# Two-layer encoder with attention, mLSTM and Fourier branches plus gated feed-forward

A Trainium2 kernel in raw Bass, and a series of changes to it. Each change is traced through the code, then its result is given.

`plan_stages` lays out a list of stages, and PE, ACT and DVE each walk that list in their own instruction stream. Weight chunks pass through two slots and products through PSUM banks 0 and 1: PE waits for `lo_done` and `acc_read` before a chunk and raises `w_used` after it, and DVE copies the bank out and raises `acc_read`. Chunks queued by `queued_proj` and `mix` are dealt by `between` to steps of other stages, and each of these three engines handles them in its own `filled(st, idx)`. For a mix chunk DVE's `filled` does only `mix_gate` at once and keeps the chunk in `open_mix`; `mix_branch`, which raises `acc_read`, comes at the next fill, or at once for the last of the eight chunks where that is the stage's last fill. Group k counts as read when `acc_read` is k + 3, so `st.at.G + 2` means that every earlier group has been read.

## The inputs

The reference program's inputs, by name, type and shape:

~~~text
x: float32 [1, 512, 1024]
norm_mix_g: float32 [2, 1024]
w_in: float32 [2, 1024, 8976]
mlstm_gate_bias: float32 [2, 4, 4]
qk_norm_g: float32 [2, 2, 64]
mlstm_norm_g: float32 [2, 512]
diff_lambda: float32 [2, 4, 64]
diff_norm_g: float32 [2, 128]
rel_bias: float32 [32, 4]
w_branch: float32 [2, 4, 512, 1024]
w_out: float32 [2, 1024, 1024]
norm_ffn_g: float32 [2, 1024]
w_up: float32 [2, 1024, 5632]
conv_w: float32 [2, 3, 2816]
conv_b: float32 [2, 2816]
w_down: float32 [2, 2816, 1024]
final_norm_g: float32 [1024]
norm_g_2: float32 [2, 4, 1024]
rel_bias_2: float32 [32, 8]
w_in_even_2: float32 [1, 1024, 3072]
w_out_even_2: float32 [1, 1024, 1024]
w_sc_2: float32 [1, 3, 512]
w_in_odd_2: float32 [1, 1024, 2560]
w_out_odd_2: float32 [1, 1024, 1024]
w_cc_2: float32 [1, 31, 512]
b_cc_2: float32 [1, 512]
ln_cc_g_2: float32 [1, 512]
ln_cc_b_2: float32 [1, 512]
w_up_2: float32 [2, 1024, 5632]
w_ffn_conv_2: float32 [2, 3, 2816]
b_ffn_conv_2: float32 [2, 2816]
w_down_2: float32 [2, 2816, 1024]
~~~

## The kernel

This version passes the check below. Parts that the changes do not touch are left out, as marked.

~~~python
from contextlib import ExitStack
import numpy as np
import concourse.bass as bass
from concourse import mybir
F32 = mybir.dt.float32
F32R = mybir.dt.float32r
ALU = mybir.AluOpType
ACT = mybir.ActivationFunctionType
AX_X = mybir.AxisListType.X
P = 128
S = 512
NT = S // P
D_MODEL = 1024
KT = D_MODEL // P
DEPTH = 2
EPS = 1e-6
HEAD_DIM = 64
WIDTH = 512
BT = WIDTH // P
D_FF = 2816
FT = D_FF // P
N_BRANCHES = 4
MLSTM_HEADS = 4
DIFF_HEADS = 4
DIL_HEADS = 8
REL_BUCKETS = 32
CC_TAPS = 31
NEG = -1e30
FAR = 3e38
DIFF_BUCKET_STARTS = [8, 12, 16, 23, 32, 46, 64, 91]
DIL_BUCKET_STARTS = [16, 22, 30, 40, 54, 73, 99, 134, 182, 246, 332, 450]
DIL_PAIRS = ((128, 1), (512, 4), (2048, 16))
DIFF_VEC = 2 * S - 1
DIL_VEC = S + P - 1
PAD = 544
# ... lines 36 to 51 left out
COLS, N_COLS = column_plan()
# ... lines 53 to 59 left out
    def copy(self):
        c = Counts()
        c.g, c.G, c.square, c.added, c.summed = self.g, self.G, self.square, self.added, self.summed
        c.stat, c.norm, c.vt, c.unit, c.head, c.group = self.stat, self.norm, self.vt, self.unit, self.head, self.group
        c.y, c.mix, c.merged, c.ffn, c.rope = self.y, self.mix, self.merged, self.ffn, self.rope
        c.fourier, c.table, c.dft, c.gates, c.ln = self.fourier, self.table, self.dft, self.gates, self.ln
        c.u, c.x = self.u, self.x
        return c
# ... lines 68 to 81 left out
D_QK, D_V = range(0, 8), range(24, 28)
C_QK, C_V, C_O, C_GATES = range(28, 36), range(36, 40), range(24, 28), 40
B_Q, B_K, B_V = range(36, 40), 42, 43
A_IN = range(28, 32)
SECOND_QKV = range(24, 36)
GATE_B, GATE_C, XA = range(0, 4), range(4, 8), range(36, 40)
def plan_stages():
    stages = []
    n = Counts()
    def add(kind, **what):
        st = Stage(kind, n.copy(), **what)
        stages.append(st)
        return st
    queue = []
    def weights(kind, src, chunks, blocks, groups, first=0, **what):
        assert not queue
        st = add(kind, src=src, chunks=chunks, blocks=blocks, first=first, **what)
        n.g += chunks
        n.G += groups
        return st
    def queued(kind, src, chunks, blocks, first, **what):
# ... lines 103 to 105 left out
        queue.extend((st, c) for c in range(chunks))
    def between(st, steps):
        for step in steps:
            st.fill.setdefault(step, []).append(queue.pop(0))
            n.g += 1
            n.G += 1
    def refreshed(split, on_pe=False):
        n.square += KT
        n.summed += KT if on_pe else 0
# ... lines 115 to 120 left out
    def queued_proj(src, first, dst):
        queued("proj", src, len(dst), KT, first, dst=dst)
    def normed(what, tiles, l, fill=()):
        st = add("normed", what=what, tiles=tiles, layer=l)
        n.norm += len(tiles)
        between(st, fill)
    def vprep(tiles, fresh=True):
        add("vprep", tiles=tiles, fresh=fresh)
        n.vt += len(tiles)
    def units(what, heads, per_group, l=0, fill=0, over=None, taps=0):
        st = add("units", what=what, heads=heads, per_group=per_group, layer=l, taps=taps)
        n.unit += heads * NT
        n.head += heads
        n.group += heads // per_group
        between(st, [k * (over or heads * NT) // fill for k in range(fill)])
    def post(tiles, second=False, second_y=False, fill=()):
        st = add("post", tiles=tiles, second=second, second_y=second_y)
        n.y += len(tiles)
        between(st, fill)
    def mix(l, b, plan=weights):
        what = dict(first=b * KT, first_branch=b == 0, last_branch=b == N_BRANCHES - 1, second_y=b == 1)
        if plan == weights:
            weights("mix", f"w_mix{l}", KT, KT + BT, KT, **what)
        else:
            queued("mix", f"w_mix{l}", KT, KT + BT, **what)
        n.mix += KT
        n.merged += KT if b == N_BRANCHES - 1 else 0
# ... lines 148 to 152 left out
    for l in range(DEPTH):
# ... lines 154 to 160 left out
        n.table += 1
        proj(w_in, 8, D_V)
        vprep(D_V)
        queued_proj(w_in, 12, [C_GATES, *C_V, *C_O, *C_QK])
        units("diff", DIFF_HEADS, 1, l, fill=11)
        vprep(C_V, fresh=False)
        normed("diff", D_QK[:4], l, fill=range(4))
        gates = add("gates", layer=l)
        n.gates += 1
        between(gates, [0, 0])
        post(D_QK[:4])
        queued_proj(w_in, 29, [*B_Q, B_K, B_V])
        mix(l, 0, queued)
        units("mlstm", MLSTM_HEADS, 1, l, fill=8)
        normed("mlstm", C_QK[:4], l, fill=[0, 2])
        post(C_QK[:4], second_y=True, fill=[0])
        normed("qk", [*B_Q, B_K], l, fill=[0, 2])
        rope = add("rope", tiles=[*B_Q, B_K])
        n.rope += 5
        between(rope, [1])
        vprep([B_V], fresh=False)
        mix(l, 1, queued)
        queued_proj(w_in, 35, A_IN)
        units("gqa", 8, 2, l, fill=12)
        add("dft")
        n.dft += 1
        post(B_Q)
        mix(l, 2)
        add("fourier")
        n.fourier += 4
# ... lines 191 to 193 left out
        refreshed(True)
        up(f"w_up{l}", f"conv_w{l}", f"conv_b{l}", False)
        last = l == DEPTH - 1
        weights("down", f"w_down{l}", 2 * KT, FT // 2, KT, gain=None if last else f"norm_mix{l + 1}",
# ... lines 198 to 248 left out
class Steps:
    def __init__(self, eng, sem):
        self.eng, self.sem, self.count = eng, sem, 0
    def did(self, ins):
        ins.then_inc(self.sem, 1)
        self.count = self.count + 1
    def settle(self, back=0):
        self.eng.wait_ge(self.sem, self.count - back)
def wait(eng, sem, value):
    if not isinstance(value, int) or value > 0:
        eng.wait_ge(sem, value)
def build_program(nc, dram, out):
# ... lines 261 to 271 left out
    TILE = S * 4
    with ctx:
# ... lines 274 to 279 left out
        W_BLOCKS = KT + BT
# ... lines 281 to 325 left out
        EPS_C, QG, DG, LAM, LSUM, LEXP, DSUM = 0, 1, 3, 5, 7, 11, 15
# ... lines 327 to 337 left out
        diff_scratch = nc.dram_tensor("diff_scratch", [DIFF_HEADS, P, 2 * S], F32).ap()
        dil_scratch = nc.dram_tensor("dil_scratch", [DIL_HEADS, P, 640], F32).ap()
        bank = [ctx.enter_context(nc.psum_tensor(f"bank{i}", [P, S], F32)) for i in range(8)]
        GATE, SMALL, TP, PV, SUM = 2, 3, 6, 7, 7
        def sem(name):
            return ctx.enter_context(nc.semaphore(name))
# ... lines 344 to 420 left out
        ALL_CONSTS = 16 * len(const_list)
        def col(name, k, tap=0, per=0):
            first = COLS[name][0] + tap * per
            return cols[:, bass.ds(first + k, 1)]
        def head_rows(j):
            return slice(HEAD_DIM * (j % 2), HEAD_DIM * (j % 2) + HEAD_DIM)
        def unit_place(st, idx):
            return idx // NT, idx % NT
# ... lines 429 to 436 left out
        CAUSAL = ("dilated", "stick")
# ... lines 438 to 471 left out
        def _(pe):
# ... lines 473 to 486 left out
            def chunk(st, c, par, xs, ready=None):
                g, slot, acc = st.at.g + c, (st.at.g + par) % 2, bank[(st.at.G + par) % 2]
                pe.wait_ge(lo_done, g + 3)
                pe.wait_ge(acc_read, st.at.G + c + 1)
                products(acc[:], slot, 0, xs, True, True, ready).then_inc(w_used, 1)
            def one_per_chunk(st, xs, ready):
                chunk(st, 0, 0, xs, ready)
                each(pe, st.chunks, lambda c, par: chunk(st, c, par, xs), first=1)
            def mix_chunk(st, c, par, ready=None):
# ... lines 496 to 498 left out
                products(bank[GATE][:], slot, 0, us, True, True).then_inc(gate_done, 1)
                pe.wait_ge(acc_read, st.at.G + c + 1)
                products(bank[(st.at.G + par) % 2][:], slot, KT, ys2 if st.second_y else ys, True, True,
                         ready).then_inc(w_used, 1)
            def filled(st, idx):
                for f, c in st.fill.get(idx, ()):
                    if f.kind == "proj":
                        chunk(f, c, c % 2, us)
                    else:
                        mix_chunk(f, c, c % 2, (y_ready, f.at.y - BT) if c == 0 else None)
# ... lines 509 to 517 left out
            def do_norm(st):
                if st.final:
                    return
                if st.kind == "refresh":
                    pe.wait_ge(x_in[0], 48)
                wait(pe, std_ready, st.at.stat)
                for k in range(KT):
                    pe.wait_ge(sq_done, st.at.square + k + 1)
                    pe.matmul(bank[SUM][:], ones[:], wk[:, k % 2, :], start=k == 0, stop=k == KT - 1).then_inc(sq_summed, 1)
            def do_stat(st):
                if st.on_pe:
                    return
                pe.wait_ge(ss_added, st.at.added + 2)
                wait(pe, std_ready, st.at.stat)
                pe.matmul(bank[SUM][:], ones[:], wk[:, 4, :], start=True, stop=True).then_inc(ss_summed, 1)
            def do_proj(st):
                one_per_chunk(st, us, (u_ready, st.at.u - KT))
# ... lines 535 to 544 left out
            def do_down(st):
                hs = tiles(h_hi, h_lo, FT)
                half = FT // 2
                def body(m, par, first=False):
                    acc = bank[(st.at.G + par) % 2]
                    pe.wait_ge(acc_read, st.at.G + m + 1)
                    for j in range(2):
                        slot = (st.at.g + j) % 2
                        pe.wait_ge(lo_done, st.at.g + 2 * m + j + 3)
                        products(acc[:], slot, 0, hs[half * j:half * (j + 1)], j == 0, j == 1,
                                 (h_ready, st.at.ffn - FT + half * j) if first else None).then_inc(w_used, 1)
                body(0, 0, True)
                each(pe, KT, body, first=1)
            def do_normed(st):
                sums = {"qk": pair_ones, "mlstm": ones, "diff": ones}[st.what]
                for i in range(len(st.tiles)):
                    q = st.at.norm + i
                    pe.wait_ge(n_sq, q + 1)
                    wait(pe, n_std, q - 1)
                    pe.matmul(bank[SMALL + i % 2][:], sums[:], wk[:, i % 2, :], start=True, stop=True).then_inc(n_sum, 1)
                    filled(st, i)
                pe.wait_ge(n_std, st.at.norm + len(st.tiles))
            def do_rope(st):
                pe.wait_ge(n_done, st.at.norm)
                for i, t in enumerate(st.tiles):
                    wait(pe, rope_done, st.at.rope + i - 1)
                    pe.matmul(bank[SMALL + i % 2][:], rot[:], proj[:, t, :], start=True, stop=True).then_inc(rot_done, 1)
                    filled(st, i)
                pe.wait_ge(rope_done, st.at.rope + len(st.tiles))
            def do_vprep(st):
                if st.fresh:
                    pe.wait_ge(acc_read, st.at.G + 2)
                for i, v in enumerate(st.tiles):
                    wait(pe, v_copied, st.at.vt + i - 1)
                    for t in range(NT):
                        mm = pe.transpose(bank[SMALL + i % 2][:, t * P:(t + 1) * P],
                                          proj[:, v, t * P:(t + 1) * P], ident[:])
                    mm.then_inc(vt_done, 1)
                pe.wait_ge(v_copied, st.at.vt + len(st.tiles))
            def do_gates(st):
                pe.wait_ge(g_biased, st.at.gates + 1)
                pe.matmul(bank[SMALL][0:HEAD_DIM, :], shift[:], proj[:, C_GATES, :], start=True, stop=True).then_inc(g_moved, 1)
                filled(st, 0)
                pe.wait_ge(g_scan, st.at.gates + 1)
                for t in range(NT):
                    mm = pe.transpose(bank[SMALL + 1][:, t * HEAD_DIM:(t + 1) * HEAD_DIM],
                                      decay[0:HEAD_DIM, t * P:(t + 1) * P], ident[0:HEAD_DIM, 0:HEAD_DIM])
                mm.then_inc(g_turned, 1)
                pe.wait_ge(g_copied, st.at.gates + 1)
            def do_units(st):
                what, total = st.what, st.heads * NT
                def cast(idx):
                    j, i = unit_place(st, idx)
                    if i == 0:
                        wait(pe, pre_ready, st.at.unit + idx)
                        for d in range(2):
                            row = ident[0:HEAD_DIM, 32 * d + j:32 * d + j + 1].to_broadcast([HEAD_DIM, P])
                            mm = pe.matmul(bank[SMALL + 1 + d][:], row, c_rows[0:HEAD_DIM, :], start=True, stop=True)
                        mm.then_inc(cast_done, 1)
                def scores(idx):
                    j, i = unit_place(st, idx)
                    n = st.at.unit + idx
                    qt, kt, rows, _ = qkv_tiles(what, j)
                    at = slice(i * P, (i + 1) * P)
                    if what == "mlstm":
                        wait(pe, probs_ready, n)
                        mm = pe.matmul(bank[SMALL][:], proj[:, qt, at], proj[:, kt, :], start=True, stop=True)
                    elif what == "diff":
                        wait(pe, pre_ready, n - 1)
                        for m in range(2):
                            rows = head_rows(m)
                            mm = pe.matmul(bank[2 + 2 * (n % 2) + m][:], proj[rows, qt, at], proj[rows, kt, :],
                                           start=True, stop=True)
                    else:
                        wait(pe, exp_done if what == "gqa" else pre_ready, n - 1)
                        w = (i + 1) * P if what in CAUSAL else S
                        mm = pe.matmul(bank[SMALL + n % 2][:, 0:w], proj[rows, qt, at], proj[rows, kt, 0:w],
                                       start=True, stop=True)
                    mm.then_inc(scores_ready, 1)
                def turn(idx):
                    j, i = unit_place(st, idx)
                    n = st.at.unit + idx
                    pe.wait_ge(probs_ready, n + 1)
                    wait(pe, pt_copied, n)
                    for t in range(i + 1 if what in CAUSAL else NT):
                        mm = pe.transpose(bank[TP][:, t * P:(t + 1) * P], wk[:, 4 + n % 2, t * P:(t + 1) * P], ident[:])
                    mm.then_inc(tp_done, 1)
                def mixed(j):
                    pe.wait_ge(pt_copied, st.at.unit + (j + 1) * NT)
                    group = st.at.group + j // st.per_group
                    if j % st.per_group == 0:
                        wait(pe, pv_read, group)
                    *_, at = qkv_tiles(what, j)
                    rows = head_rows(j) if st.per_group == 2 else slice(0, P)
                    for t in range(NT):
                        lo = t * P if what in CAUSAL else 0
                        mm = pe.matmul(bank[PV][rows, lo:S], v_tok[:, t, at], probs_t[:, t, lo:S],
                                       start=t == 0, stop=t == NT - 1)
                    mm.then_inc(pv_done, 1)
                if what == "mlstm":
                    pe.wait_ge(g_scan, st.at.gates)
                    cast(0)
                    scores(0)
                else:
                    scores(0)
                    scores(1)
                for idx in range(total + 1):
                    if what == "mlstm":
                        if idx + 1 < total:
                            cast(idx + 1)
                        filled(st, idx)
                        if idx + 1 < total:
                            scores(idx + 1)
                    else:
                        if idx + 2 < total:
                            scores(idx + 2)
                        filled(st, idx)
                    if idx < total:
                        turn(idx)
                    if idx >= 1 and idx % NT == 0:
                        mixed(idx // NT - 1)
            def do_post(st):
                for k in range(len(st.tiles)):
                    filled(st, k)
            def do_fourier(st):
                pe.wait_ge(acc_read, st.at.G + 2)
                pe.wait_ge(dft_in, 16 * st.at.dft)
                def features(f):
                    wait(pe, pq_copied, 2 * (st.at.fourier + f))
                    for t in range(NT):
                        mm = pe.matmul(bank[SMALL + t // 2][:, (t % 2) * 2 * P:(t % 2 + 1) * 2 * P],
# ... lines 676 to 678 left out
                def tokens(f):
                    pe.wait_ge(pq_copied, 2 * (st.at.fourier + f + 1))
                    wait(pe, y_ready, st.at.y + f)
                    for t in range(NT):
                        for part in range(2):
# ... lines 684 to 707 left out
        def _(act):
# ... lines 709 to 721 left out
            def steps(st, body, per=1):
                pairs = (st.chunks - 2) // (2 * per)
                if pairs > 0:
                    with act.Fori(0, pairs) as i:
                        for k in range(2):
                            body(2 * i + k, k, True)
                for c in range(2 * pairs, st.chunks // per):
                    body(c, c % 2, False)
            def tile(t, k):
                return t[:, k, :]
            def split_u(k, gain):
                act.activation(tile(u_hi, k), tile(x, k), ACT.Copy, scale=col(gain, k)).then_inc(u_hi_done, 1)
            def tanh(st, c, par):
                gate = padded[:, par, 0:S]
                act.wait_ge(gate_ready, st.at.mix + c + 2)
                act.activation(gate, gate, ACT.Tanh, scale=0.5).then_inc(tanh_done, 1)
            def filled(st, idx):
                for f, c in st.fill.get(idx, ()):
                    if f.kind == "mix":
                        tanh(f, c, c % 2)
                    ahead(f, c, c % 2, False)
# ... lines 743 to 778 left out
            def do_table(st):
                act.wait_ge(bias_out, 32)
                wait(act, w_used, st.first + 2 if st.first else 0)
                heads, width, scratch, table = ((DIFF_HEADS, 2 * S - P, diff_scratch, diff_table) if st.what == "diff"
                                                else (DIL_HEADS, S, dil_scratch, dil_table))
# ... lines 784 to 796 left out
            def residual(st, c, par):
                act.wait_ge(acc_read, st.at.G + c + 3)
                act.wait_ge(ss_added, st.at.added + c + 1)
                src = x if st.residual else out_out if st.kind == "out" else down_out
# ... lines 801 to 817 left out
                    ahead(st, 2 * f, 0, looped)
                    act.wait_ge(conv_done, st.at.ffn + f + 1)
                    act.activation(wk[:, par, :], wk[:, par, :], gelu).then_inc(act_done, 1)
                    ahead(st, 2 * f + 1, 1, looped)
                    act.wait_ge(hidden_ready, st.at.ffn + f + 1)
                    act.activation(tile(h_hi, f), wk[:, 4 + par, :], ACT.Copy).then_inc(h_hi_done, 1)
                steps(st, body, 2)
            def do_normed(st):
                dim = HEAD_DIM if st.what == "qk" else P
                act.wait_ge(pv_read, st.at.group)
                wait(act, tp_done, st.at.unit)
                if st.what == "mlstm":
                    for h in range(MLSTM_HEADS):
                        act.activation(proj[:, C_O[h], :], proj[:, C_O[h], :], ACT.Sigmoid).then_inc(o_gate, 1)
                def square(i):
                    act.activation(wk[:, i % 2, :], proj[:, st.tiles[i], :], ACT.Square).then_inc(n_sq, 1)
                square(0)
                square(1)
                for i in range(len(st.tiles)):
                    q = st.at.norm + i
                    act.wait_ge(n_sum, q + 1)
                    if i >= 2:
                        act.wait_ge(n_done, q - 1)
                    act.activation(wk[:, 2 + i % 2, :], bank[SMALL + i % 2][:], ACT.Sqrt, scale=1.0 / dim,
                                   bias=small[:, EPS_C:EPS_C + 1]).then_inc(n_std, 1)
                    if i + 2 < len(st.tiles):
                        square(i + 2)
                    filled(st, i)
            def do_rope(st):
                for i in range(len(st.tiles)):
                    filled(st, i)
            def do_vprep(st):
                wait(act, pv_done, st.at.head)
                wait(act, four_done, st.at.fourier)
                for i in range(len(st.tiles)):
                    act.wait_ge(vt_done, st.at.vt + i + 1)
                    act.activation(v_tok[:, :, i * P:(i + 1) * P],
                                   bank[SMALL + i % 2][:].rearrange("p (t f) -> p t f", t=NT), ACT.Copy).then_inc(v_copied, 1)
            def do_gates(st):
                act.wait_ge(g_biased, st.at.gates + 1)
                f = proj[0:HEAD_DIM, C_GATES, :]
                buf = wk[0:HEAD_DIM, 0, :]
                own.did(act.activation(buf, f, ACT.Abs))
                own.settle()
                own.did(act.activation(buf, buf, ACT.Exp, scale=-1.0))
                own.settle()
                act.activation(buf, buf, ACT.Ln, bias=1.0).then_inc(g_log, 1)
                filled(st, 0)
                act.wait_ge(g_turned, st.at.gates + 1)
                act.activation(decay_t[:], bank[SMALL + 1][:, 0:NT * HEAD_DIM].rearrange("p (t f) -> p t f", t=NT), ACT.Copy)\
                   .then_inc(g_copied, 1)
            def do_units(st):
                what, total = st.what, st.heads * NT
                def weigh(idx):
                    j, i = unit_place(st, idx)
                    n = st.at.unit + idx
                    b = n % 2
                    sc, prob = stat[:, b, :], wk[:, 4 + b, :]
                    act.wait_ge(pre_ready, n + 1)
                    if what == "gqa":
                        wait(act, tp_done, n - 1)
                        act.activation(prob, bank[SMALL + b][:], ACT.Exp, bias=sc[:, 0:1], accum_out=sc[:, 1:2])\
                           .then_inc(exp_done, 1)
                    elif what == "diff":
                        for m in range(2):
                            e = wk[:, 2 * b + m, :]
                            ins = act.activation(e, e, ACT.Exp, scale=-1.0, bias=sc[:, m:m + 1], accum_out=sc[:, 2 + m:3 + m])
                        ins.then_inc(exp_done, 1)
                    elif what == "mlstm":
                        spans = [slice(0, (i + 1) * P), slice(i * P, S)]
                        for d in range(2):
                            e = wk[:, 2 * b + d, spans[d]]
                            act.activation(e, e, ACT.Exp, bias=sc[:, 2 + d:3 + d])
                            ins = act.activation(sc[:, 4 + d:5 + d], decay_t[:, i, 32 * d + j:32 * d + j + 1], ACT.Exp,
                                                 scale=-1.0, bias=sc[:, 2 + d:3 + d])
                        ins.then_inc(exp_done, 1)
                    elif what == "dilated":
                        w = (i + 1) * P
                        wait(act, tp_done, n - 1)
                        act.activation(prob[:, 0:w], wk[:, b, 0:w], ACT.Exp, scale=-1.0, bias=sc[:, 0:1],
                                       accum_out=sc[:, 1:2]).then_inc(exp_done, 1)
                    else:
                        z = wk[:, b, 0:(i + 1) * P]
                        wait(act, tp_done, n - 1)
                        act.activation(wk[:, 2 + b, 0:(i + 1) * P], z, ACT.Sigmoid, scale=-1.0)
                        act.activation(prob[:, 0:(i + 1) * P], z, ACT.Sigmoid).then_inc(exp_done, 1)
                def copy(idx):
                    j, i = unit_place(st, idx)
                    n = st.at.unit + idx
                    nt = i + 1 if what in CAUSAL else NT
                    act.wait_ge(tp_done, n + 1)
                    if i == 0:
                        wait(act, pv_done, st.at.head + j)
                    act.activation(probs_t[:, 0:nt, i * P:(i + 1) * P],
                                   bank[TP][:, 0:nt * P].rearrange("p (t f) -> p t f", t=nt), ACT.Copy)\
                       .then_inc(pt_copied, 1)
                for idx in range(total + 1):
                    if idx < total:
                        weigh(idx)
                    if idx >= 1:
                        copy(idx - 1)
                    filled(st, idx)
            def do_dft(st):
                act.wait_ge(pv_done, st.at.head)
                act.dma_start(dft_seq[:], dram["dft_seq"]).then_inc(dft_in, 16)
            def do_post(st):
                if not st.second_y:
                    wait(act, w_used, st.at.g + 2)
                hi = u_hi if st.second else y2_hi if st.second_y else y_hi
                for k, t in enumerate(st.tiles):
                    y = st.at.y + k
                    if st.second and t < BT:
                        if st.at.ln:
                            act.wait_ge(ln_act, 2 * BT + 1)
                        else:
                            act.wait_ge(ya_ready, t + 1)
                    else:
                        act.wait_ge(pv_read, st.at.group)
                        wait(act, n_done, st.at.norm)
                    act.activation(hi[:, k, :], proj[:, t, :], ACT.Copy).then_inc(y_hi_done, 1)
                    filled(st, k)
            def do_fourier(st):
                act.wait_ge(w_used, st.at.g + 2)
                act.wait_ge(acc_read, st.at.G + 2)
                for f in range(BT + 1):
                    if f < BT:
# ... lines 944 to 951 left out
            def do_glu(st):
                act.wait_ge(acc_read, st.at.G + 2)
                for t in range(BT):
                    act.activation(proj[:, 4 + t, :], proj[:, 4 + t, :], ACT.Sigmoid).then_inc(glu_sig, 1)
# ... lines 956 to 975 left out
        def _(dve):
            own = Steps(dve, dve_step)
            TT, TS, STT = dve.tensor_tensor, dve.tensor_scalar, dve.scalar_tensor_tensor
# ... lines 979 to 987 left out
            def split_u(k, ur, gain):
                dve.wait_ge(u_hi_done, ur + 1)
                STT(tile(u_lo, k), tile(x, k), col(gain, k), tile(u_hi, k).bitcast(F32), ALU.mult, ALU.subtract)\
                    .then_inc(u_ready, 1)
# ... lines 992 to 1031 left out
            def proj_chunk(st, c, par, dst):
                dve.wait_ge(w_used, st.at.g + c + 3)
                TT(tile(proj, dst), bank[(st.at.G + par) % 2][:], rstd[:], ALU.mult).then_inc(acc_read, 1)
            def conv_taps(first, last):
                for k in range(first, last):
                    j, t = divmod(k, BT)
                    acc, src, w = proj[:, t, :], cc_in[:, t, j:j + S], col("w_cc", t, j, BT)
                    if j == 0:
                        ins = TS(acc, src, w, col("b_cc", t), ALU.mult, ALU.add)
                    else:
                        dve.wait_ge(taps_done, k - BT + 1)
                        ins = STT(acc, src, w, acc, ALU.mult, ALU.add)
                    ins.then_inc(taps_done, 1)
# ... lines 1045 to 1054 left out
            def mix_branch(st, c, par):
# ... lines 1056 to 1058 left out
                into = tile(merged, c) if st.first_branch else part
                STT(into, part, 1.0, bank[(st.at.G + par) % 2][:], ALU.add, ALU.mult).then_inc(acc_read, 1)
                if st.first_branch:
                    return
                dve.wait_ge(acc_read, st.at.G + c + 3)
                if not st.last_branch:
                    TT(tile(merged, c), tile(merged, c), part, ALU.add).then_inc(dve_step, 1)
# ... lines 1066 to 1073 left out
            open_mix = []
            def filled(st, idx):
                def add_branch():
                    f, c = open_mix.pop()
                    mix_branch(f, c, c % 2)
                    merged_written(f, 1)
                for f, c in st.fill.get(idx, ()):
                    if open_mix:
                        add_branch()
                    if f.kind == "proj":
                        proj_chunk(f, c, c % 2, f.dst[c])
                    else:
                        mix_gate(f, c, c % 2)
                        open_mix.append((f, c))
                if open_mix and idx == max(st.fill) and open_mix[0][1] == KT - 1:
                    add_branch()
# ... lines 1090 to 1095 left out
            def residual(st, c, par):
                acc = bank[(st.at.G + par) % 2]
                if st.residual:
                    TT(tile(x, c), tile(x, c), acc[:], ALU.add).then_inc(acc_read, 1)
                else:
                    dve.tensor_copy(tile(out_out if st.kind == "out" else down_out, c), acc[:]).then_inc(acc_read, 1)
                add_squares(st.at.square + c, st.at.added + c, par)
                if st.split:
# ... lines 1104 to 1116 left out
            def do_up(st):
# ... lines 1118 to 1122 left out
                def body(f, par):
                    own.count = c0 + per * f
                    row, conv, hid = padded[:, par, :], wk[:, par, :], wk[:, 4 + par, :]
                    dve.wait_ge(w_used, st.at.g + 2 * f + 3)
                    TT(row[:, start:start + S], bank[st.at.G % 2][:], rstd[:], ALU.mult).then_inc(acc_read, 1)
                    dve.wait_ge(acc_read, st.at.G + 2 * f + 3)
                    own.did(TS(conv, row[:, 1:1 + S], col(st.w, f, 1, FT), col(st.b, f), ALU.mult, ALU.add))
                    own.settle()
# ... lines 1131 to 1133 left out
                    dve.wait_ge(w_used, st.at.g + 2 * f + 4)
                    TT(wk[:, 2 + par, :], bank[(st.at.G + 1) % 2][:], rstd[:], ALU.mult).then_inc(acc_read, 1)
                    dve.wait_ge(act_done, st.at.ffn + f + 1)
                    dve.wait_ge(acc_read, st.at.G + 2 * f + 4)
                    TT(hid, conv, wk[:, 2 + par, :], ALU.mult).then_inc(hidden_ready, 1)
                    dve.wait_ge(h_hi_done, st.at.ffn + f + 1)
# ... lines 1140 to 1142 left out
            def do_post_norm(st):
                src = {"out": out_out, "down": down_out, "x": x}[st.source]
                for k in range(KT + 2):
                    if k < KT:
                        ins = STT(tile(src, k), tile(src, k), col(st.gain, k), rstd[:], ALU.mult, ALU.mult)
                        if st.source == "x":
                            ins.then_inc(x_ready, 1)
                        else:
                            own.did(ins)
                    if st.source != "x" and 1 <= k <= KT:
                        own.settle(1 if k < KT else 0)
                        TT(tile(x, k - 1), tile(x, k - 1), tile(src, k - 1), ALU.add).then_inc(x_ready, 1)
                    if not st.final and k >= 2:
                        split_u(k - 2, st.at.u + k - 2, st.next_gain)
            def do_normed(st):
                l = st.layer
                for i, t in enumerate(st.tiles):
                    q = st.at.norm + i
                    r = wk[:, 4 + i % 2, :]
                    gain = {"qk": small[:, QG + l:QG + l + 1] if i < 4 else col(f"k_gain{l}", 0),
                            "mlstm": col(f"mlstm_gain{l}", i), "diff": small[:, DG + l:DG + l + 1]}[st.what]
                    dve.wait_ge(n_std, q + 1)
                    own.did(dve.reciprocal(r, wk[:, 2 + i % 2, :]))
                    own.settle()
                    if st.what == "mlstm":
                        own.did(STT(proj[:, t, :], proj[:, t, :], gain, r, ALU.mult, ALU.mult))
                        own.settle()
                        dve.wait_ge(o_gate, MLSTM_HEADS * l + i + 1)
                        TT(proj[:, t, :], proj[:, t, :], proj[:, C_O[i], :], ALU.mult).then_inc(n_done, 1)
                    else:
                        STT(proj[:, t, :], proj[:, t, :], gain, r, ALU.mult, ALU.mult).then_inc(n_done, 1)
                    filled(st, i)
            def do_rope(st):
                dve.wait_ge(n_done, st.at.norm)
                for i, t in enumerate(st.tiles):
                    a, b = wk[:, 2 * (i % 2), :], wk[:, 2 * (i % 2) + 1, :]
                    own.did(TT(a, proj[:, t, :], cos[:], ALU.mult))
                    dve.wait_ge(rot_done, st.at.rope + i + 1)
                    own.did(TT(b, bank[SMALL + i % 2][:], sin[:], ALU.mult))
                    own.settle()
                    TT(proj[:, t, :], a, b, ALU.add).then_inc(rope_done, 1)
                    filled(st, i)
            def do_gates(st):
                dve.wait_ge(acc_read, st.at.G + 2)
                gates = proj[:, C_GATES, :]
                TS(gates, gates, col(f"gate_bias{st.layer}", 0), None, ALU.add).then_inc(g_biased, 1)
                own.did(dve.memset(decay[0:HEAD_DIM, :], 0.0))
                dve.wait_ge(g_log, st.at.gates + 1)
                dve.wait_ge(g_biased, st.at.gates + 1)
                lf = log_f[0:HEAD_DIM, :]
                own.did(STT(lf, proj[0:HEAD_DIM, C_GATES, :], 0.0, wk[0:HEAD_DIM, 0, :], ALU.min, ALU.subtract))
                own.settle()
                H = MLSTM_HEADS
                one = ones[:, 0:1]
                own.did(dve.tensor_tensor_scan(decay[0:H, :], one[0:H].to_broadcast([H, S]), lf[0:H, :], 0.0,
                                               ALU.mult, ALU.add))
                own.did(dve.tensor_tensor_scan(decay[32:32 + H, ::-1], one[32:32 + H].to_broadcast([H, S]),
                                               log_f[32:32 + H, ::-1], 0.0, ALU.mult, ALU.add))
                own.settle()
                dve.wait_ge(g_moved, st.at.gates + 1)
                TT(c_rows[0:HEAD_DIM, :], bank[SMALL][0:HEAD_DIM, :], decay[0:HEAD_DIM, :], ALU.subtract).then_inc(g_scan, 1)
                filled(st, 0)
            def do_units(st):
                what, total = st.what, st.heads * NT
                if what in ("diff", "dilated"):
                    dve.wait_ge(table_in, 16 * st.at.table)
                def pre(idx):
                    j, i = unit_place(st, idx)
                    n = st.at.unit + idx
                    b = n % 2
                    sc = stat[:, b, :]
                    x0 = S - P - i * P
                    w = (i + 1) * P
                    wait(dve, probs_ready, n - 1)
                    if what != "mlstm":
                        dve.wait_ge(scores_ready, n + 1)
                    if what == "gqa":
                        dve.tensor_reduce(sc[:, 0:1], bank[SMALL + b][:], AX_X, ALU.max, negate=True).then_inc(pre_ready, 1)
                    elif what == "diff":
                        for m in range(2):
                            ins = dve.tensor_tensor_reduce(
                                out=wk[:, 2 * b + m, :], in0=bank[2 + 2 * b + m][:], in1=diff_table[:, j, x0:x0 + S],
                                scale=-HEAD_DIM ** -0.5, scalar=FAR, op0=ALU.add, op1=ALU.min, accum_out=sc[:, m:m + 1])
                        ins.then_inc(pre_ready, 1)
                    elif what == "mlstm":
                        dve.wait_ge(cast_done, MLSTM_HEADS * st.layer + j + 1)
                        own.did(dve.tensor_tensor_reduce(
                            out=wk[:, 2 * b, 0:w], in0=bank[SMALL + 1][:, 0:w], in1=mask_past[:, x0:S], scale=1.0, scalar=0.0,
                            op0=ALU.add, op1=ALU.max, accum_out=sc[:, 0:1]))
                        own.did(dve.tensor_tensor_reduce(
                            out=wk[:, 2 * b + 1, i * P:S], in0=bank[SMALL + 2][:, i * P:S], in1=mask_future[:, 0:S - i * P], scale=1.0,
                            scalar=0.0, op0=ALU.add, op1=ALU.max, accum_out=sc[:, 1:2]))
                        own.settle()
                        TS(sc[:, 2:4], sc[:, 0:2], -1.0, None, ALU.mult).then_inc(pre_ready, 1)
                    elif what == "dilated":
                        dve.tensor_tensor_reduce(
                            out=wk[:, b, 0:w], in0=bank[SMALL + b][:, 0:w], in1=dil_table[:, j, x0:S], scale=-HEAD_DIM ** -0.5,
                            scalar=FAR, op0=ALU.add, op1=ALU.min, accum_out=sc[:, 0:1]).then_inc(pre_ready, 1)
                    else:
                        STT(wk[:, b, 0:w], bank[SMALL + b][:, 0:w], HEAD_DIM ** -0.5, mask_strict[:, x0:S], ALU.mult, ALU.add)\
                            .then_inc(pre_ready, 1)
                def weights(idx):
# ... lines 1245 to 1255 left out
                    elif what == "diff":
                        own.did(dve.reciprocal(sc[:, 4:6], sc[:, 2:4]))
                        own.settle()
                        own.did(TT(sc[:, 6:7], sc[:, 5:6], small[:, LAM + st.layer:LAM + st.layer + 1], ALU.mult))
                        wait(dve, tp_done, n - 1)
                        own.did(TS(prob, wk[:, 2 * b, :], sc[:, 4:5], None, ALU.mult))
                        own.settle()
                        STT(prob, wk[:, 2 * b + 1, :], sc[:, 6:7], prob, ALU.mult, ALU.add).then_inc(probs_ready, 1)
                    elif what == "mlstm":
# ... lines 1265 to 1275 left out
                        own.settle()
                        wait(dve, tp_done, n - 1)
                        own.did(TS(prob[:, 0:w], past, sc[:, 10:11], None, ALU.mult))
                        if w < S:
# ... lines 1280 to 1290 left out
                def copy_out(j):
                    group = st.at.group + j // st.per_group
                    qt = qkv_tiles(what, j)[0]
                    dve.wait_ge(pv_done, st.at.head + j + 1)
                    dve.tensor_copy(proj[:, qt, :], bank[PV][:]).then_inc(pv_read, 1)
                done = CC_TAPS * BT - st.taps
                if what == "stick":
                    own.did(dve.memset(suffix[:, :, S:S + 1], 1.0))
                    own.settle()
                pre(0)
                for idx in range(total + 2):
                    if idx + 1 < total:
                        pre(idx + 1)
                    if idx < total:
                        weights(idx)
                        filled(st, idx)
                        if st.taps:
                            conv_taps(done + st.taps * idx // total, done + st.taps * (idx + 1) // total)
                        if what == "dilated" and idx >= total - BT:
                            even_conv(idx - (total - BT))
                    if idx >= 2 and (idx - 1) % (NT * st.per_group) == 0:
                        copy_out((idx - 1) // NT - 1)
            def do_post(st):
                for k, t in enumerate(st.tiles):
                    hi, lo = (u_hi, u_lo) if st.second else (y2_hi, y2_lo) if st.second_y else (y_hi, y_lo)
                    dve.wait_ge(y_hi_done, st.at.y + k + 1)
                    TT(lo[:, k, :], proj[:, t, :], hi[:, k, :].bitcast(F32), ALU.subtract).then_inc(y_ready, 1)
                    filled(st, k)
            def do_fourier(st):
                for f in range(BT):
# ... lines 1321 to 1333 left out
            def do_glu(st):
                own.did(dve.memset(cc_in[:, :, 0:CC_TAPS - 1], 0.0))
                dve.wait_ge(acc_read, st.at.G + 2)
                for t in range(BT):
                    dve.wait_ge(glu_sig, t + 1)
# ... lines 1339 to 1357 left out
def shape_constants():
# ... lines 1359 to 1398 left out
    c["count_dil"] = np.tile(log_count.astype(f32), (DIL_HEADS, 1))
# ... lines 1400 to 1403 left out
def lay_out(a):
# ... lines 1405 to 1411 left out
    for l in range(DEPTH):
# ... lines 1413 to 1437 left out
        put(f"q_gain{l}", np.tile(a["qk_norm_g"][l, 0], 2))
        put(f"k_gain{l}", np.tile(a["qk_norm_g"][l, 1], 2))
# ... lines 1440 to 1463 left out
def kernel(**inputs):
# ... lines 1465 to 1468 left out
    dram = {name: nc.dram_tensor(f"in_{name}", a.shape, F32, kind="ExternalInput").ap() for name, a in arrays.items()}
    out = nc.dram_tensor("out_0", (P, KT, S), F32, kind="ExternalOutput").ap()
# ... lines 1471 to 1475 left out
~~~

## The check

Each version is built for the chip and then run in the instruction-level simulator with its race detector on. The run must end, and the outputs must be finite and agree with the reference within bounds. A version can fail by a data race (a PSUM bank conflict among them), a semaphore race, a deadlock, NaN or inf, wrong values, a read of memory that it has not written, or a refusal by the build. The simulator fills memory that was never written with NaN and refuses most reads of bytes that still belong to an earlier tile.

## Change 1, to the kernel above

~~~diff
--- before.py
+++ after.py
@@ -167,7 +167,7 @@
         normed("diff", D_QK[:4], l, fill=range(4))
         gates = add("gates", layer=l)
         n.gates += 1
-        between(gates, [0, 0])
+        between(gates, [0, 1])
         post(D_QK[:4])
         queued_proj(w_in, 29, [*B_Q, B_K, B_V])
         mix(l, 0, queued)
@@ -559,17 +559,17 @@
                 sums = {"qk": pair_ones, "mlstm": ones, "diff": ones}[st.what]
                 for i in range(len(st.tiles)):
                     q = st.at.norm + i
+                    filled(st, i)
                     pe.wait_ge(n_sq, q + 1)
                     wait(pe, n_std, q - 1)
                     pe.matmul(bank[SMALL + i % 2][:], sums[:], wk[:, i % 2, :], start=True, stop=True).then_inc(n_sum, 1)
-                    filled(st, i)
                 pe.wait_ge(n_std, st.at.norm + len(st.tiles))
             def do_rope(st):
                 pe.wait_ge(n_done, st.at.norm)
                 for i, t in enumerate(st.tiles):
+                    filled(st, i)
                     wait(pe, rope_done, st.at.rope + i - 1)
                     pe.matmul(bank[SMALL + i % 2][:], rot[:], proj[:, t, :], start=True, stop=True).then_inc(rot_done, 1)
-                    filled(st, i)
                 pe.wait_ge(rope_done, st.at.rope + len(st.tiles))
             def do_vprep(st):
                 if st.fresh:
@@ -582,9 +582,10 @@
                     mm.then_inc(vt_done, 1)
                 pe.wait_ge(v_copied, st.at.vt + len(st.tiles))
             def do_gates(st):
+                filled(st, 0)
                 pe.wait_ge(g_biased, st.at.gates + 1)
                 pe.matmul(bank[SMALL][0:HEAD_DIM, :], shift[:], proj[:, C_GATES, :], start=True, stop=True).then_inc(g_moved, 1)
-                filled(st, 0)
+                filled(st, 1)
                 pe.wait_ge(g_scan, st.at.gates + 1)
                 for t in range(NT):
                     mm = pe.transpose(bank[SMALL + 1][:, t * HEAD_DIM:(t + 1) * HEAD_DIM],
@@ -866,6 +867,7 @@
                 act.wait_ge(g_turned, st.at.gates + 1)
                 act.activation(decay_t[:], bank[SMALL + 1][:, 0:NT * HEAD_DIM].rearrange("p (t f) -> p t f", t=NT), ACT.Copy)\
                    .then_inc(g_copied, 1)
+                filled(st, 1)
             def do_units(st):
                 what, total = st.what, st.heads * NT
                 def weigh(idx):
@@ -916,7 +918,7 @@
                         weigh(idx)
                     if idx >= 1:
                         copy(idx - 1)
-                    filled(st, idx)
+                        filled(st, idx - 1)
             def do_dft(st):
                 act.wait_ge(pv_done, st.at.head)
                 act.dma_start(dft_seq[:], dram["dft_seq"]).then_inc(dft_in, 16)
@@ -1187,6 +1189,7 @@
                 gates = proj[:, C_GATES, :]
                 TS(gates, gates, col(f"gate_bias{st.layer}", 0), None, ALU.add).then_inc(g_biased, 1)
                 own.did(dve.memset(decay[0:HEAD_DIM, :], 0.0))
+                filled(st, 0)
                 dve.wait_ge(g_log, st.at.gates + 1)
                 dve.wait_ge(g_biased, st.at.gates + 1)
                 lf = log_f[0:HEAD_DIM, :]
@@ -1201,7 +1204,7 @@
                 own.settle()
                 dve.wait_ge(g_moved, st.at.gates + 1)
                 TT(c_rows[0:HEAD_DIM, :], bank[SMALL][0:HEAD_DIM, :], decay[0:HEAD_DIM, :], ALU.subtract).then_inc(g_scan, 1)
-                filled(st, 0)
+                filled(st, 1)
             def do_units(st):
                 what, total = st.what, st.heads * NT
                 if what in ("diff", "dilated"):
@@ -1303,7 +1306,9 @@
                         pre(idx + 1)
                     if idx < total:
                         weights(idx)
-                        filled(st, idx)
+                    if 1 <= idx <= total:
+                        filled(st, idx - 1)
+                    if idx < total:
                         if st.taps:
                             conv_taps(done + st.taps * idx // total, done + st.taps * (idx + 1) // total)
                         if what == "dilated" and idx >= total - BT:
~~~

The change spreads the two fills of `gates` over steps 0 and 1 and moves the `filled` calls of several stages on PE, ACT and DVE. Two things are to be checked: whether in `do_units` each `filled` step waits only on work the other engines reach without it, and whether in `do_gates` all three engines run both steps in an order that lets `g_scan` be reached.

In unit iteration s PE issues `filled(st, s)` ahead of `turn(s)`. ACT takes step s in iteration s + 1 after `weigh(s + 1)` and `copy(s)`, DVE in iteration s + 1 after `weights(s + 1)`. `copy(s)` needs `turn(s)` and earlier heads' `mixed`, and `weights(s + 1)` needs the `weigh(s + 1)` issued before ACT's fill, so `tanh` waits for a `mix_gate` that DVE can reach. PE's `acc_read` wait asks for the group two fills back, at step s - 2 or before, which DVE reads by iteration s - 1.

In `do_gates` one chunk lies at step 0 and one at step 1. PE issues step 0, then the `shift` matmul, then step 1, all before its `g_scan` wait. DVE takes step 0 ahead of `g_log`, passes `g_log` and `g_moved`, raises `g_scan` and takes step 1. ACT takes step 0 after `Ln` and step 1 after its `decay_t` copy. Each step is taken once per engine, and nothing that `g_scan` needs stands behind it.

Verdict: it passes the check.

Result: the version passed the check.

## Change 2, to the kernel above

~~~diff
--- before.py
+++ after.py
@@ -582,9 +582,10 @@
                     mm.then_inc(vt_done, 1)
                 pe.wait_ge(v_copied, st.at.vt + len(st.tiles))
             def do_gates(st):
+                filled(st, 0)
                 pe.wait_ge(g_biased, st.at.gates + 1)
                 pe.matmul(bank[SMALL][0:HEAD_DIM, :], shift[:], proj[:, C_GATES, :], start=True, stop=True).then_inc(g_moved, 1)
-                filled(st, 0)
+                filled(st, 1)
                 pe.wait_ge(g_scan, st.at.gates + 1)
                 for t in range(NT):
                     mm = pe.transpose(bank[SMALL + 1][:, t * HEAD_DIM:(t + 1) * HEAD_DIM],
@@ -595,7 +596,7 @@
                 what, total = st.what, st.heads * NT
                 def cast(idx):
                     j, i = unit_place(st, idx)
-                    if i == 0:
+                    if i == 0 and idx < total:
                         wait(pe, pre_ready, st.at.unit + idx)
                         for d in range(2):
                             row = ident[0:HEAD_DIM, 32 * d + j:32 * d + j + 1].to_broadcast([HEAD_DIM, P])
@@ -650,9 +651,7 @@
                     scores(1)
                 for idx in range(total + 1):
                     if what == "mlstm":
-                        if idx + 1 < total:
-                            cast(idx + 1)
-                        filled(st, idx)
+                        cast(idx + 2)
                         if idx + 1 < total:
                             scores(idx + 1)
                     else:
@@ -663,6 +662,8 @@
                         turn(idx)
                     if idx >= 1 and idx % NT == 0:
                         mixed(idx // NT - 1)
+                    if what == "mlstm":
+                        filled(st, idx)
             def do_post(st):
                 for k in range(len(st.tiles)):
                     filled(st, k)
~~~

On PE the change runs the fills of `do_gates` before the `shift` matmul, and in the mlstm units issues `cast` one step earlier and `filled` after `turn` and `mixed`. Two things are to be checked: whether `cast(idx + 2)` overwrites its banks only after their last `pre` has read them, and whether ACT and DVE can reach everything PE awaits before its later `filled`.

`cast(a)` writes `bank[SMALL + 1]` and `bank[SMALL + 2]` only for a = 0, 4, 8, 12; `idx < total` drops 16. It waits for `pre_ready` at `st.at.unit + a`, which is `pre(a - 1)`, the last `pre` of the head before, and that count rises only after `own.settle()` has covered both bank reads. DVE issues `pre(a - 1)` at the start of iteration a - 2, behind `weights(a - 3)`, whose scores PE issued in iteration a - 4. The banks are free when they are overwritten.

In iteration s PE passes `scores(s + 1)`, `turn(s)` and, at multiples of 4, `mixed` before `filled(st, s)`. These wait for `weights(s)`, for `copy(s - 1)` and for the previous head's `copy_out`. DVE issues `weights(s)`, and ACT `weigh(s)` and `copy(s - 1)`, before their own `filled(st, s)`; `pre(s + 1)` has its `cast` from iteration s - 1. In `do_gates` both chunks lie at step 0, and their `acc_read` waits ask for groups already read in `normed`.

Verdict: it passes the check.

Result: the version passed the check.

## Change 3, to the kernel above

~~~diff
--- before.py
+++ after.py
@@ -167,7 +167,7 @@
         normed("diff", D_QK[:4], l, fill=range(4))
         gates = add("gates", layer=l)
         n.gates += 1
-        between(gates, [0, 0])
+        between(gates, [0, 1])
         post(D_QK[:4])
         queued_proj(w_in, 29, [*B_Q, B_K, B_V])
         mix(l, 0, queued)
@@ -559,17 +559,17 @@
                 sums = {"qk": pair_ones, "mlstm": ones, "diff": ones}[st.what]
                 for i in range(len(st.tiles)):
                     q = st.at.norm + i
+                    filled(st, i)
                     pe.wait_ge(n_sq, q + 1)
                     wait(pe, n_std, q - 1)
                     pe.matmul(bank[SMALL + i % 2][:], sums[:], wk[:, i % 2, :], start=True, stop=True).then_inc(n_sum, 1)
-                    filled(st, i)
                 pe.wait_ge(n_std, st.at.norm + len(st.tiles))
             def do_rope(st):
                 pe.wait_ge(n_done, st.at.norm)
                 for i, t in enumerate(st.tiles):
+                    filled(st, i)
                     wait(pe, rope_done, st.at.rope + i - 1)
                     pe.matmul(bank[SMALL + i % 2][:], rot[:], proj[:, t, :], start=True, stop=True).then_inc(rot_done, 1)
-                    filled(st, i)
                 pe.wait_ge(rope_done, st.at.rope + len(st.tiles))
             def do_vprep(st):
                 if st.fresh:
@@ -582,9 +582,10 @@
                     mm.then_inc(vt_done, 1)
                 pe.wait_ge(v_copied, st.at.vt + len(st.tiles))
             def do_gates(st):
+                filled(st, 0)
                 pe.wait_ge(g_biased, st.at.gates + 1)
                 pe.matmul(bank[SMALL][0:HEAD_DIM, :], shift[:], proj[:, C_GATES, :], start=True, stop=True).then_inc(g_moved, 1)
-                filled(st, 0)
+                filled(st, 1)
                 pe.wait_ge(g_scan, st.at.gates + 1)
                 for t in range(NT):
                     mm = pe.transpose(bank[SMALL + 1][:, t * HEAD_DIM:(t + 1) * HEAD_DIM],
@@ -866,6 +867,7 @@
                 act.wait_ge(g_turned, st.at.gates + 1)
                 act.activation(decay_t[:], bank[SMALL + 1][:, 0:NT * HEAD_DIM].rearrange("p (t f) -> p t f", t=NT), ACT.Copy)\
                    .then_inc(g_copied, 1)
+                filled(st, 1)
             def do_units(st):
                 what, total = st.what, st.heads * NT
                 def weigh(idx):
@@ -1187,6 +1189,7 @@
                 gates = proj[:, C_GATES, :]
                 TS(gates, gates, col(f"gate_bias{st.layer}", 0), None, ALU.add).then_inc(g_biased, 1)
                 own.did(dve.memset(decay[0:HEAD_DIM, :], 0.0))
+                filled(st, 0)
                 dve.wait_ge(g_log, st.at.gates + 1)
                 dve.wait_ge(g_biased, st.at.gates + 1)
                 lf = log_f[0:HEAD_DIM, :]
~~~

The change spreads the two fills of `gates` over steps 0 and 1, moves PE fills ahead of their matmuls, and adds `filled` calls in `do_gates` on PE, ACT and DVE. Two things are to be checked: whether `filled` on PE in `do_normed` and `do_rope` waits only on work already reachable, and whether DVE's `do_gates` handles each step of `st.fill` exactly once.

In `do_normed` PE's `filled(st, i)` waits for `lo_done` and for the `acc_read` of the group two fills back. That group belongs to step i - 2 or to an earlier stage, behind matmuls PE has already issued. In `do_rope` the one fill, mix chunk 7, asks for chunk 5, which DVE closed when it opened chunk 6. This place holds.

Let G be `st.at.G` of `gates`: group G lies at step 0, group G + 1 at step 1. DVE calls `filled(st, 0)` after the `memset` and `filled(st, 0)` again after raising `g_scan`; it never calls step 1. `acc_read` is G + 2 at entry, G + 3 after the first copy, G + 4 after the second. PE's next group, G + 2 at step 0 of the mlstm units, uses the bank of group G and waits for G + 3, which the first copy gives. `g_scan` precedes the second copy, so nothing orders PE's write after that read, and the Trainium skill's PSUM page calls such an overlap a collision. Step 1's tile is also not written by this stage, but its reader comes later.

Verdict: it fails with a data race.

Result: the version failed with a data race.

~~~text
PsumBankConflict: PSUM bank conflict (core 0): PE WRITE(bank1) and the earlier DVE READ(bank1) both use PSUM bank 1, partitions 0-31, and nothing orders them: the earlier instruction is DVE instruction #200 and engine PE is only synchronized with DVE instructions through #199. Two engines may not access one 2048-byte PSUM bank within the same 32-partition quadrant at the same time, reads included and whether or not their bytes overlap (here partitions 0-127 on DVE and 0-127 on PE): the bank is one single-ported RAM per partition and the hardware does not arbitrate. On trn2 the NEFF runs to completion and NRT reports TRAINIUM_NC_ERROR_TYPE_PSUM_COLLISION (NRT_EXEC_COMPLETED_WITH_ERR, code 1004), a colliding read can return corrupted data and a colliding Activation or DVE write is mostly dropped; measured for every pairing of a PE write, an Activation read or write and a DVE read or write in one block, clean across quadrants and across banks. Order the two with a semaphore wait, or put them on different banks. (neuron-cc's scheduler fences such pairs, in a pass concourse does not run; Tile serializes the accesses to each PSUM bank.)
[cut]
~~~

## Change 4, on top of change 1

~~~diff
--- before.py
+++ after.py
@@ -559,17 +559,17 @@
                 sums = {"qk": pair_ones, "mlstm": ones, "diff": ones}[st.what]
                 for i in range(len(st.tiles)):
                     q = st.at.norm + i
-                    filled(st, i)
                     pe.wait_ge(n_sq, q + 1)
                     wait(pe, n_std, q - 1)
                     pe.matmul(bank[SMALL + i % 2][:], sums[:], wk[:, i % 2, :], start=True, stop=True).then_inc(n_sum, 1)
+                    filled(st, i)
                 pe.wait_ge(n_std, st.at.norm + len(st.tiles))
             def do_rope(st):
                 pe.wait_ge(n_done, st.at.norm)
                 for i, t in enumerate(st.tiles):
-                    filled(st, i)
                     wait(pe, rope_done, st.at.rope + i - 1)
                     pe.matmul(bank[SMALL + i % 2][:], rot[:], proj[:, t, :], start=True, stop=True).then_inc(rot_done, 1)
+                    filled(st, i)
                 pe.wait_ge(rope_done, st.at.rope + len(st.tiles))
             def do_vprep(st):
                 if st.fresh:
@@ -582,10 +582,9 @@
                     mm.then_inc(vt_done, 1)
                 pe.wait_ge(v_copied, st.at.vt + len(st.tiles))
             def do_gates(st):
-                filled(st, 0)
                 pe.wait_ge(g_biased, st.at.gates + 1)
                 pe.matmul(bank[SMALL][0:HEAD_DIM, :], shift[:], proj[:, C_GATES, :], start=True, stop=True).then_inc(g_moved, 1)
-                filled(st, 1)
+                filled(st, 0)
                 pe.wait_ge(g_scan, st.at.gates + 1)
                 for t in range(NT):
                     mm = pe.transpose(bank[SMALL + 1][:, t * HEAD_DIM:(t + 1) * HEAD_DIM],
@@ -867,7 +866,6 @@
                 act.wait_ge(g_turned, st.at.gates + 1)
                 act.activation(decay_t[:], bank[SMALL + 1][:, 0:NT * HEAD_DIM].rearrange("p (t f) -> p t f", t=NT), ACT.Copy)\
                    .then_inc(g_copied, 1)
-                filled(st, 1)
             def do_units(st):
                 what, total = st.what, st.heads * NT
                 def weigh(idx):
@@ -918,7 +916,7 @@
                         weigh(idx)
                     if idx >= 1:
                         copy(idx - 1)
-                        filled(st, idx - 1)
+                    filled(st, idx)
             def do_dft(st):
                 act.wait_ge(pv_done, st.at.head)
                 act.dma_start(dft_seq[:], dram["dft_seq"]).then_inc(dft_in, 16)
~~~

The change puts the PE and ACT `filled` calls back to their earlier places and step numbers, leaving the plan of `gates` and the DVE calls as they are. Two things are to be checked: whether ACT's `tanh` in `do_units` can get `gate_ready` before the `weigh` that DVE needs next, and whether PE and ACT visit every step of the `gates` fill in `do_gates`.

ACT takes `filled(st, idx)` between `weigh(idx)` and `weigh(idx + 1)`, while DVE takes step idx in iteration idx + 1, after `weights(idx + 1)`. For mix chunk 0, at step 12, `tanh` waits for `gate_ready` behind `weights(13)`, which needs `weigh(13)`: a ring. Another fault is met earlier, at step 0.

Call the `gates` chunk at step 1 chunk g. PE and ACT call only `filled(st, 0)`, so PE never multiplies g. `w_used` is g + 2 after chunk g - 1 and only g + 3 after chunk g + 1, at step 0 of the mlstm units. That satisfies DVE's step 1 and ACT's `do_post`, but chunk g + 1 counts as used at g + 4. ACT's `ahead` for it, in `filled(st, 0)`, can hand on its slot only then, so ACT stops before `weigh(1)`. DVE lacks `exp_done` for `weights(1)`. PE's `scores(2)` waits for `probs_ready` at `st.at.unit + 2` with one less there, and its next chunk, at step 2, stands behind it. The three engines wait in a circle.

Verdict: it deadlocks.

Result: the version deadlocked.

~~~text
DeadlockException: Deadlock detected!
simulate(): machine quiescent with 15 timeline(s) still parked — deadlock:
  Core 0: ACT waits for PE, PE waits for DVE, DVE waits for ACT.
  The program has branches, so an instruction said to be still to come may never run.
  Core 0: ACT is stuck at I-11253 (Activation, kernel.py:714): w_used (Sem107) is 31 and must be >= 32. PE I-2718 (Matmult, kernel.py:482) would add 1, but comes 30 instructions after I-2686, where PE is stuck; 180 more instructions would add to it.
  Core 0: PE is stuck at I-2686 (Matmult, kernel.py:611): probs_ready (Sem140) is 17 and must be >= 18. DVE I-14937 (TensorScalarPtr, kernel.py:1284) would ad
~~~
